# A change to a kernel

A Trainium2 kernel in raw Bass. Each change is traced through the code before it is run; then its result is given, and at the end why.

## The inputs

From the reference program:

~~~python
D_MODEL = 1024
BATCH = 1
SEQ = 512
DEPTH = 2
GRID_W = 64
CTX_LEN = 256
N_EVEN = (DEPTH + 1) // 2
N_ODD = DEPTH // 2
EPS = 1e-6
ML_HEADS = 4
ML_DK = 64
ML_DV = 128
ML_CHUNK = 64
SC_WIDTH = D_MODEL // 2
CONV_K = 3
HYB_SIZES = (ML_HEADS * ML_DK, ML_HEADS * ML_DK, ML_HEADS * ML_DV, ML_HEADS * ML_DV, 4 * ML_HEADS, SC_WIDTH, SC_WIDTH, SC_WIDTH)
HYB_IN = sum(HYB_SIZES)
HYB_OUT = ML_HEADS * ML_DV + SC_WIDTH
ATT_HEADS = 16
KV_HEADS = 4
HEAD_DIM = 64
ATT_IN = (ATT_HEADS + 2 * KV_HEADS) * HEAD_DIM
Q_BLOCK = 128
ROPE_THETA = 10000.0
MLP_HIDDEN = 4 * D_MODEL
D_MIX = D_MODEL
D_POOL = D_MIX // 2
D_SGU = D_MIX // 2
POOL_WINDOWS = (2, 4, 8, 16)
N_POOL_GROUPS = len(POOL_WINDOWS)
POOL_GROUP_DIM = D_POOL // N_POOL_GROUPS
CHUNK = 128
SGU_HEADS = 4
SGU_HEAD_DIM = D_SGU // SGU_HEADS
D_IN = D_POOL + 2 * D_SGU
D_FF = 2816
CONV_WIDTH = 3
N_MOD = 6
DEEPNORM_ALPHA = (2.0 * DEPTH) ** 0.25
DEEPNORM_BETA = (8.0 * DEPTH) ** -0.25
LN_EPS = 1e-5
def setup_inputs(seed=0):
    out = dict(first_inputs(seed))
    for name, value in second_inputs(seed + 1).items():
        if name != "x":
            out[name + "_2"] = value
    return out
def setup_inputs(seed=0):
    import zlib
    import numpy as np
    out = dict(_drawn_inputs(seed))
    spreads = {}
    factors = {'mlstm_norm_g': 4.865, 'q_norm_g': 8.0, 'k_norm_g': 8.0}
    for name, (base, spread) in spreads.items():
        noise = np.random.default_rng([zlib.crc32(name.encode()), seed]).standard_normal(out[name].shape)
        drawn = base * np.exp(spread * noise) if base else spread * noise
        out[name] = __import__('jax').numpy.asarray(drawn.astype(out[name].dtype))
    for name, factor in factors.items():
        out[name] = (out[name] * factor).astype(out[name].dtype)
    return out
~~~

## The kernel

This version passes the check below. Parts that the changes do not touch are left out, as marked.

~~~python
from contextlib import ExitStack
import numpy as np
import concourse.bass as bass
from concourse import mybir
ALU = mybir.AluOpType
ACT = mybir.ActivationFunctionType
AX = mybir.AxisListType
F32 = mybir.dt.float32
F32R = mybir.dt.float32r
P = 128
D = 1024
KD = D // P
NC, NX = 256, 512
NT = NC + NX
TT = NT // P
MH, DK, DV = 4, 64, 128
SCW = 512
HID = 4096
AH, KVH, HD = 16, 4, 64
FF = 2816
SGH = 4
GRID_W = 64
# ... lines 23 to 26 left out
GW = 36
PADW = NT + 4
N_HYB, N_OUT, N_MLP, N_ATT, N_MIX = 25, 8, 64, 12, 12
CH = 8
# ... lines 31 to 51 left out
VEC_AT, VEC_N = dict(_at), _n
C_ID, C_ONE, C_BD, C_ROT, C_MF, C_MB, C_TRI, C_RC = [P * i for i in range(8)]
# ... lines 54 to 72 left out
def wait(eng, sem, at):
    if not isinstance(at, At):
        at = At(at)
    if at.positive():
        eng.wait_ge(sem, at.value())
def build(nc, xin, cvec, wstream, adaw, firstw, vecs_d, consts_d, rope_d, poolw_d, sguw_d, rows_d, out):
    ctx = ExitStack()
    with ctx:
        def sb(name, shape, dt=F32, where=ctx):
            return where.enter_context(nc.sbuf_tensor(name, shape, dt))
        def sem(name):
            return ctx.enter_context(nc.semaphore(name))
        X = sb("X", [P, KD, NT])
# ... lines 86 to 90 left out
        VEC = sb("VEC", [P, VEC_N])
        CON = sb("CON", [P, CON_N])
        Junk = sb("Junk", [P, D])
        MOD = sb("MOD", [P, 2, 2, ADA])
        MRAW = sb("MRAW", [P, 2, 2, ADA])
        GAIN = sb("GAIN", [P, 2, 2, 2, KD])
        OFFS = sb("OFFS", [P, 2, KD])
        LNA = sb("LNA", [P, 4, KD])
# ... lines 99 to 101 left out
        ACOL = sb("ACOL", [P, TT, GW])
        small = sb("small", [P, 56])
        RCOL = small[:, 32:56]
        ident = CON[:, C_ID:C_ID + P]
# ... lines 106 to 112 left out
        HQ = sb("HQ", [P, 2, NT], where=hyb)
        HK = sb("HK", [P, 2, NT], where=hyb)
        p0 = ExitStack()
        FIRST = sb("FIRST", [P, N_FIRST, D], where=p0)
        p0.close()
        HV = sb("HV", [P, TT, MH * DV], where=hyb)
        SO = sb("SO", [P, MH, NT], where=hyb)
        CY = sb("CY", [P, 4, 772], where=hyb)
        RM = sb("RM", [P, NT], where=hyb)
        p1 = ExitStack()
        h0 = [sb("h0_hi", [P, KD, NT], F32R, p1), sb("h0_lo", [P, KD, NT], F32R, p1)]
        rows = [sb(f"rows{i}", [P, NT], where=p1) for i in range(3)]
        p1.close()
        pn = ExitStack()
        NUM = [sb("num_f", [P, MH, NT], where=pn), sb("num_b", [P, MH, NT], where=pn)]
# ... lines 128 to 130 left out
        Mb = sb("Mb", [P, NT], where=p2)
        MD = sb("MD", [P, NT], where=p2)
        DN = sb("DN", [P, NT], where=p2)
        p3 = ExitStack()
        PW = sum(NT - P * i for i in range(TT))
        PB = sb("PB", [P, 2, PW], where=p3)
# ... lines 137 to 144 left out
        att = ExitStack()
        AQ = sb("AQ", [P, 8, NX], where=att)
        AK = sb("AK", [P, 2, NT], where=att)
        AV = sb("AV", [P, TT, KVH * HD], where=att)
        p5 = ExitStack()
        h2 = [sb("h2_hi", [P, KD, NT], F32R, p5), sb("h2_lo", [P, KD, NT], F32R, p5)]
        ROPE = sb("ROPE", [P, 2, NX], where=p5)
        QN = sb("QN", [P, 2, NT], where=p5)
        RT = sb("RT", [P, NX], where=p5)
# ... lines 154 to 161 stand in the diff
        p6.close()
        att.close()
        p7 = ExitStack()
        h3 = [sb("h3_hi", [P, KD, NX], F32R, p7), sb("h3_lo", [P, KD, NX], F32R, p7)]
        hid1 = [sb("hid1_hi", [P, CH, NX], F32R, p7), sb("hid1_lo", [P, CH, NX], F32R, p7)]
        p7.close()
        p8 = ExitStack()
        hs = [sb("hs_hi", [P, KD, NX], F32R, p8), sb("hs_lo", [P, KD, NX], F32R, p8)]
        p9 = ExitStack()
        ms = [sb("ms_hi", [P, KD, NX], F32R, p9), sb("ms_lo", [P, KD, NX], F32R, p9)]
        PAD = 16
        PA = sb("PA", [P, SGH, PAD + NX], where=p9)
        PS = sb("PS", [P, 2, PAD + NX], where=p9)
        PO = sb("PO", [P, NX], where=p9)
        UG = sb("UG", [P, SGH, NX], where=p9)
        VT = sb("VT", [P, 4, NX], where=p9)
        SW = sb("SW", [P, SGH, P], where=p9)
        POW = sb("POW", [P, SGH, P], where=p9)
        ROW = sb("ROW", [P, 3, NX], where=p9)
        p9.close()
        hid2 = [sb("hid2_hi", [P, CH, NX], F32R, p8), sb("hid2_lo", [P, CH, NX], F32R, p8)]
        GP = sb("GP", [P, 2, 2 + NX], where=p8)
        CV = sb("CV", [P, 2, NX], where=p8)
        p8.close()
# ... lines 186 to 191 stand in the diff
        col_sigmoid, col_silu, first_done = map(sem, ("col_sigmoid", "col_silu", "first_done"))
        w_raw = [sem(f"w_raw{i}") for i in range(4)]
        ada_raw = [sem(f"ada_raw{i}") for i in range(2)]
        const_in, c2_in = map(sem, ("const_in", "c2_in"))
        x_in = [sem(f"x_in{i}") for i in range(2)]
        c_in, small_in, late_in, out_dma = map(sem, ("c_in", "small_in", "late_in", "out_dma"))
        w_hi, w_lo, tile_done = map(sem, ("w_hi", "w_lo", "tile_done"))
        tile_free = [sem(f"tile_free{i}") for i in range(2)]
        ada_used, silu_done, silu_ready = map(sem, ("ada_used", "silu_done", "silu_ready"))
        cb_free, mods, vlink = map(sem, ("cb_free", "mods", "vlink"))
        src_ready, hid_ready = map(sem, ("src_ready", "hid_ready"))
        sq_ready, acc_used, std_ready, rstd_ready, nt_ready, nhi_ready = map(
            sem, ("sq_ready", "acc_used", "std_ready", "rstd_ready", "nt_ready", "nhi_ready"))
        col_done, spread_done, var_ready, ln_f_ready = map(sem, ("col_done", "spread_done", "var_ready", "ln_f_ready"))
        gate_step, turned, turn_used = map(sem, ("gate_step", "turned", "turn_used"))
        cu_done, acol_ps, acol_ready = map(sem, ("cu_done", "acol_ps", "acol_ready"))
        m_ps, m_used, md_ready, d_ready, sc_done, p_ready, pv_done, num_used = map(
            sem, ("m_ps", "m_used", "md_ready", "d_ready", "sc_done", "p_ready", "pv_done", "num_used"))
        stab_in, stab_ready, den_read, den_ready, den_spread, den_spread_used, hrstd_ready, chi_ready = map(
            sem, ("stab_in", "stab_ready", "den_read", "den_ready", "den_spread", "den_spread_used", "hrstd_ready",
                  "chi_ready"))
        hsum_ready, hsq_ready, hstat_done, hstd_ready, ht_ready, hhi_ready = map(
            sem, ("hsum_ready", "hsq_ready", "hstat_done", "hstd_ready", "ht_ready", "hhi_ready"))
# ... lines 215 to 223 stand in the diff
            sem, ("v_var", "v_std", "v_normed", "tri_ready", "gated_ps", "gated_ready", "mix_hi"))
        ffconv0, ffconv, ffgelu, ffhi = map(sem, ("ffconv0", "ffconv", "ffgelu", "ffhi"))
        FULL, LAT = (0, NT), (NC, NT)
        def parts(rng):
            return [(0, NC), (NC, NT)] if rng == FULL else [(NC, NT)]
        S_N0, S_MIX, S_N1, S_N2, S_AO, S_N3 = range(6)
        def s_set(l, what):
            return 6 + 3 * l + what
        def freed(eng, t):
# ... lines 233 to 251 left out
        def _(sp):
# ... lines 253 to 255 left out
            for n in range(0, N_FIRST, 3):
                sp.dma_start(FIRST[:, n:n + 3, :], firstw[:, n:n + 3, :]).then_inc(first_in[n // 3], 16)
                if n == 0:
                    sp.dma_start(X[:, 0:4, :], xin[:, 0:4, :]).then_inc(x_in[0], 16)
                if n == 3:
                    sp.dma_start(CON[:, :], consts_d).then_inc(const_in, 16)
                    sp.dma_start(X[:, 4:8, :], xin[:, 4:8, :]).then_inc(x_in[1], 16)
# ... lines 263 to 285 left out
            sp.wait_ge(src_ready, 8 * S_N2 + 1)
            sp.dma_start(ROPE[:, :, :], rope_d).then_inc(late_in, 16)
            stream(T_ATT + 4, T_S)
            for l in range(2):
                t0 = T_S + l * N_S
                stream(t0, t0 + 4)
                sp.wait_ge(src_ready, 8 * s_set(l, 0) + 8)
# ... lines 293 to 296 left out
            for k in range(KD):
                sp.wait_ge(ln_x_ready, 8 * 3 + k + 1)
                sp.dma_start(out[:, k, :], X[:, k, NC:NT]).then_inc(out_dma, 16)
# ... lines 300 to 317 left out
        def _(pe):
# ... lines 319 to 331 left out
            def first_products(t, src, rng, sem, at, kt=KD, between=None):
                lag = 3 if rng == FULL else 4
                for n in range(kt + lag):
                    if between is not None:
                        between(n)
                    for e, k in ((0, n), (1, n - lag)):
# ... lines 338 to 344 left out
                        if e == 0:
                            pe.wait_ge(sem, (at + (k + 1)).value())
# ... lines 347 to 445 left out
            def scores(q, n):
                h, d = q // 2, q % 2
                kb = DK * (h % 2)
# ... lines 449 to 451 left out
                pe.matmul(G[0][:, 512 * (r % 2):512 * (r % 2) + b - a], HK[kb:kb + DK, h // 2, P * i:P * (i + 1)],
                          HQ[kb:kb + DK, h // 2, a:b], start=True, stop=True).then_inc(sc_done, 1)
            def values(q, n):
# ... lines 455 to 462 left out
                pe.matmul(G[1][row:row + 1, NC + a:NC + b], ones[:, 0:1], probs, start=n in (0, 1), stop=n in (2, 7),
                          skip_group_check=True)
# ... lines 465 to 503 left out
            first_products(At(T_HOUT), mixed, FULL, src_ready, At(8 * S_MIX), between=last_head)
# ... lines 505 to 510 left out
            def qk_stats(n, rng):
                pe.wait_ge(qk_sq, n + 1)
                wait(pe, qk_std, n)
                for a, b in parts(rng):
                    last = pe.matmul(ps(B4, a, b), blockones, SQ[:, n % 2, a:b], start=True, stop=True)
                last.then_inc(qk_stat, 1)
            def qk_rotate(n):
# ... lines 518 to 521 left out
                pe.matmul(B6[:, 0:NX], rotate, QN[:, n % 2, NC:NT], start=True, stop=True).then_inc(rot_done, 1)
            for t in range(N_ATT):
                rng = FULL if t < 4 else LAT
                if t == 0:
                    first_products(At(T_ATT), src, FULL, src_ready, At(8 * S_N2))
                elif t > 1:
                    product(At(T_ATT + t), src, rng)
                if 1 <= t < 3:
                    turn(4 + t - 1, 0, TT)
                if t >= 3:
                    qk_stats(t - 3, FULL if t - 3 < 2 else LAT)
                if t >= 4:
                    qk_rotate(t - 4)
# ... lines 535 to 582 stand in the diff
            for m in range(2, KD):
                product(At(T_AOUT + m), src, LAT)
            norm_stats(3, LAT)
            mlp(T_MLP1, h3, hid1, LAT, S_N3, H_M1)
            for l in range(2):
                t0 = T_S + l * N_S
                src = latent(hs)
                def pool_product(g):
                    pe.wait_ge(pooled, 4 * l + g + 1)
# ... lines 592 to 594 left out
                    if g >= 2:
                        pe.wait_ge(src_ready, 8 * s_set(l, 1) + g - 1)
                    pe.matmul(B6[:, 512 * (g % 2):512 * (g % 2) + NX], POW[:, g, :], PO[:, :], start=True,
                              stop=True).then_inc(pool_done, 1)
                def gate_product(h):
# ... lines 600 to 603 left out
                    for c in range(4):
                        last = pe.matmul(B4[:, 512 * (h % 2) + c * P:512 * (h % 2) + (c + 1) * P],
                                         VT[:, c, h * P:(h + 1) * P], SW[:, h, :], start=True, stop=True)
                    last.then_inc(gated_ps, 1)
                for t in range(N_MIX):
                    if t == 0:
                        first_products(At(t0), src, LAT, src_ready, At(8 * s_set(l, 0)))
                    elif t > 1:
                        product(At(t0 + t), src, LAT)
                    if 1 <= t < 5:
# ... lines 614 to 616 left out
                        for i in range(4):
                            last = pe.transpose(B6[:, i * P:(i + 1) * P], T[:, n % 2, i * P:(i + 1) * P], ident)
# ... lines 619 to 627 left out
                first_products(At(t0 + N_MIX), src, LAT, src_ready, At(8 * s_set(l, 1)))
# ... lines 629 to 646 left out
        def _(act):
            def split_hi(t):
                wait(act, w_raw[t % 4], (t // 4 + 1).times(16))
                wait(act, tile_done, t + -1)
                act.activation(Whi[:, t % 2, :], Wraw[:, t % 4, :], ACT.Copy).then_inc(w_hi, 1)
            def evac(t):
                split_hi(t + 2)
            def square(n, k, rng):
# ... lines 655 to 658 left out
                act.activation(dst[:, a:b], X[:, k, a:b], ACT.Square).then_inc(sq_ready, 1)
            def deviation(n, rng):
                c0, c1 = rng[0] // P, rng[1] // P
                act.wait_ge(col_done, n + 1)
                act.activation(RCOL[:, c0:c1], B4[:, c0:c1], ACT.Sqrt, scale=1.0 / D,
                               bias=VEC[:, VEC_AT["eps"]:VEC_AT["eps"] + 1]).then_inc(std_ready, 1)
            def norm(n, rng, par, which):
# ... lines 666 to 668 left out
                for k in range(KD):
                    act.wait_ge(nt_ready, 8 * n + k + 1)
                    for a, b in parts(rng):
                        v = 1 if a == 0 else 0
                        last = act.activation(dst[0][:, k, a - off:b - off], T[:, k % 2, a:b], ACT.Identity,
                                              bias=MOD[:, par, v, which * 24 + k:which * 24 + k + 1])
                    last.then_inc(nhi_ready, 1)
            def mlp(t0, hid, rng, h0_, after):
                a0, b0 = rng
                off = 0 if rng == FULL else NC
                def chunk(i):
                    for j in range(CH):
                        t = At(t0 + j, i, 16)
                        hn = At(h0_ + j, i, CH)
                        evac(t)
                        act.activation(T[:, j % 2, a0:b0], ps(G[t % 2], a0, b0), ACT.Relu).then_inc(
                            tile_free[t % 2], 1)
                        wait(act, hsq2_ready, hn + 1)
                        act.activation(hid[0][:, j, a0 - off:b0 - off], SQ[:, j % 2, a0:b0],
                                       ACT.Copy).then_inc(hidhi_ready, 1)
# ... lines 689 to 718 left out
            for t in range(N_HYB):
                evac(At(t))
                g = ps(G[t % 2], a, b)
                if t == 0:
                    gb = VEC_AT["gate_b"]
                    act.activation(rows[0][0:GW, :], g[0:GW, :], ACT.Identity,
                                   bias=VEC[0:GW, gb:gb + 1]).then_inc(gate_step, 1)
                    act.activation(rows[1][0:GW, :], g[64:64 + GW, :], ACT.Identity,
                                   bias=VEC[64:64 + GW, gb:gb + 1]).then_inc(tile_free[0], 1)
# ... lines 728 to 730 left out
                    act.activation(rows[2][0:GW, :], rows[2][0:GW, :], ACT.Exp, scale=-1.0).then_inc(gate_step, 1)
                    act.wait_ge(gate_step, 3)
                    act.activation(rows[2][0:GW, :], rows[2][0:GW, :], ACT.Ln, bias=1.0).then_inc(gate_step, 1)
                elif t < 3:
                    act.activation(HQ[:, t - 1, :], g, ACT.Copy).then_inc(tile_free[t % 2], 1)
                elif t < 5:
                    act.activation(HK[:, t - 3, :], g, ACT.Copy).then_inc(tile_free[t % 2], 1)
                elif t < 9:
                    n = t - 5
                    wait(act, turned, n - 1)
                    act.activation(T[:, n % 2, 0:NT], g, ACT.Copy).then_inc(tile_free[t % 2], 1)
                elif t < 13:
                    act.activation(SO[:, t - 9, :], g, ACT.Sigmoid).then_inc(tile_free[t % 2], 1)
                elif t < 21 and t % 2 == 1:
                    n = (t - 13) // 2
                    wait(act, cu_done, n - 1)
                    act.activation(SQ[:, n % 2, 0:NT], g, ACT.Copy).then_inc(tile_free[1], 1)
            act.wait_ge(acol_ps, 1)
            act.activation(ACOL[:, :, :], B4[:, 0:TT * GW].rearrange("p (i g) -> p i g", g=GW),
                           ACT.Copy).then_inc(acol_ready, 1)
            act.wait_ge(acol_ready, 1)
            def copy_max(q):
# ... lines 753 to 755 left out
                act.activation(Mb[:, :], ps(B4, 0, NT), ACT.Copy).then_inc(m_used, 1)
            def decays(q):
# ... lines 758 to 760 left out
                for n, (i, a, b, at) in enumerate(pieces(d)):
                    bias = ACOL[:, i, 32 * d + h:32 * d + h + 1]
# ... lines 763 to 777 left out
            def numerator(q):
                act.wait_ge(pv_done, q + 1)
                act.activation(NUM[q % 2][:, q // 2, :], ps(B6, 0, NT), ACT.Copy).then_inc(num_used, 1)
# ... lines 781 to 783 left out
            def head_deviation(h):
                act.wait_ge(hstat_done, h + 1)
                act.activation(RS[:, :], ps(B4, 0, NT), ACT.Sqrt, scale=1.0 / DV,
                               bias=VEC[:, VEC_AT["eps"]:VEC_AT["eps"] + 1]).then_inc(hstd_ready, 1)
            def head_upper(h):
                act.wait_ge(ht_ready, h + 1)
                act.activation(mixa[0][:, h, :], NUM[1][:, h, :], ACT.Copy).then_inc(hhi_ready, 1)
# ... lines 791 to 814 left out
            for j in range(4):
                act.activation(mixb[0][:, j, 0:NC], CY[:, j, 1:1 + NC], ACT.Copy)
                act.activation(mixb[0][:, j, NC:NT], CY[:, j, 3 + NC:3 + NT], ACT.Copy).then_inc(chi_ready, 1)
# ... lines 818 to 838 left out
            for t in range(N_ATT):
                evac(At(T_ATT + t))
                g = G[(T_ATT + t) % 2]
                if t < 2:
                    n = 4 + t
                    wait(act, turned, n - 1)
                    act.activation(T[:, n % 2, 0:NT], ps(g, 0, NT), ACT.Copy).then_inc(
                        tile_free[(T_ATT + t) % 2], 1)
                else:
# ... lines 848 to 852 left out
                    act.activation(T[:, n % 2, a:b], ps(g, a, b), ACT.Copy).then_inc(
# ... lines 854 to 857 left out
                    if n >= 1:
                        a, b = FULL if n - 1 < 2 else LAT
                        act.wait_ge(qk_stat, n)
                        wait(act, qk_n, n - 1)
                        act.activation(RS[:, a:b], ps(B4, a, b), ACT.Sqrt, scale=1.0 / HD,
                                       bias=VEC[:, VEC_AT["eps"]:VEC_AT["eps"] + 1]).then_inc(qk_std, 1)
            act.wait_ge(qk_stat, 10)
            act.wait_ge(qk_n, 9)
# ... lines 866 to 892 stand in the diff
                    freed(act, At(T_AOUT + m - 1))
                    square(3, m - 1, LAT)
            freed(act, At(T_AOUT + KD - 1))
            square(3, KD - 1, LAT)
            norm(3, LAT, 1, 1)
            def enter(k):
                if k == 0:
                    act.wait_ge(mods, 4)
                act.activation(T[:, k % 2, 0:NX], X[:, k, NC:NT], ACT.Identity, scale=GAIN[:, 0, 0, 0, k:k + 1],
                               bias=MOD[:, 0, 0, k:k + 1]).then_inc(ln_f_ready, 1)
                act.activation(hs[0][:, k, :], X[:, k, NC:NT], ACT.Identity, scale=GAIN[:, 0, 0, 0, k:k + 1],
                               bias=MOD[:, 0, 0, k:k + 1]).then_inc(ln_hi_ready, 1)
            mlp(T_MLP1, hid1, LAT, H_M1, enter)
            def layer_norm(n):
                act.wait_ge(var_ready, n + 1)
                act.activation(RCOL[:, 2:6], RCOL[:, 2:6], ACT.Sqrt,
                               bias=VEC[:, VEC_AT["ln_eps"]:VEC_AT["ln_eps"] + 1]).then_inc(std_ready, 1)
                for k in range(KD):
                    act.wait_ge(ln_t_ready, 8 * n + k + 1)
                    if n < 3:
                        scale, bias = GAIN[:, n // 2, 1, n % 2, k:k + 1], OFFS[:, n % 2, k:k + 1]
                        act.activation(hs[0][:, k, :], T[:, k % 2, 0:NX], ACT.Identity, scale=scale,
                                       bias=bias).then_inc(ln_hi_ready, 1)
                        if k >= 2:
                            act.wait_ge(src_ready, 8 * (s_set(n // 2, 2) if n % 2 == 0 else s_set(1, 0)) + k - 1)
                        act.activation(SQ[:, k % 2, 0:NX], T[:, k % 2, 0:NX], ACT.Identity, scale=scale,
                                       bias=bias).then_inc(ln_f_ready, 1)
                    act.activation(X[:, k, NC:NT], T[:, k % 2, 0:NX], ACT.Identity, scale=LNA[:, 0, k:k + 1],
                                   bias=LNA[:, 1, k:k + 1]).then_inc(ln_x_ready, 1)
            for l in range(2):
                t0 = T_S + l * N_S
                def pooled_upper(g):
                    act.wait_ge(pool_done, 4 * l + g + 1)
                    pscale = VEC_AT["pool_scale"] + 4 * l + g
                    act.activation(ms[0][:, g, :], B6[:, 512 * (g % 2):512 * (g % 2) + NX], ACT.Copy,
                                   scale=VEC[:, pscale:pscale + 1]).then_inc(mix_hi, 1)
                for t in range(N_MIX):
                    evac(At(t0 + t))
                    g = ps(G[(t0 + t) % 2], NC, NT)
# ... lines 932 to 938 left out
                    elif t < 8:
                        act.activation(PA[:, t - 4, PAD:PAD + NX], g, ACT.Copy).then_inc(free, 1)
                    else:
                        act.activation(UG[:, t - 8, :], g, ACT.Gelu_apprx_tanh).then_inc(free, 1)
                    if t == 6:
                        act.wait_ge(v_var, l + 1)
                        act.activation(small[:, 24:28], small[:, 16:24].rearrange("p (c s) -> p c s", s=2)[:, :, 1],
                                       ACT.Sqrt, bias=VEC[:, VEC_AT["ln_eps"]:VEC_AT["ln_eps"] + 1]).then_inc(v_std, 1)
# ... lines 947 to 949 left out
                for h in range(SGH):
                    act.wait_ge(gated_ready, 4 * l + h + 1)
                    act.activation(ms[0][:, 4 + h, :], T[:, h % 2, 0:NX], ACT.Copy).then_inc(mix_hi, 1)
# ... lines 953 to 961 left out
                def chunk(i, c0, n_up, last=False):
                    for j in range(n_up):
# ... lines 964 to 966 left out
                        act.activation(GP[:, j % 2, 2:2 + NX], ps(G[t % 2], NC, NT), ACT.Copy).then_inc(
# ... lines 968 to 972 left out
                        act.activation(hid2[0][:, j, :], SQ[:, j % 2, 0:NX], ACT.Copy).then_inc(ffhi, 1)
# ... lines 974 to 987 left out
        def _(dve):
            links = [0]
            def link(ins):
                links[0] += 1
                ins.then_inc(vlink, 1)
                dve.wait_ge(vlink, links[0])
            def split_lo(t):
                wait(dve, w_hi, t + 1)
                dve.tensor_tensor(Wlo[:, t % 2, :], Wraw[:, t % 4, :], Whi[:, t % 2, :].bitcast(F32),
                                  ALU.subtract).then_inc(w_lo, 1)
# ... lines 998 to 1030 left out
            def norm(n, rng, par, which):
# ... lines 1032 to 1035 left out
                dve.reciprocal(RCOL[:, c0:c1], RCOL[:, c0:c1]).then_inc(rstd_ready, 1)
# ... lines 1037 to 1066 left out
            def mlp(t0, hid, rng, h0_, par, ada_layer, ada_par, vectors, before, after):
                a0, b0 = rng
                off = 0 if rng == FULL else NC
                def chunk(i, c0):
# ... lines 1071 to 1077 left out
                    for j in range(CH):
                        t = At(t0 + 16 * c0 + j, i, 16)
                        hn = At(h0_ + CH * c0 + j, i, CH)
# ... lines 1081 to 1189 left out
            def mask_max(q):
# ... lines 1191 to 1193 left out
                dve.tensor_tensor(MD[:, :].rearrange("p (i t) -> p i t", t=P), Mb[:, :].rearrange("p (i t) -> p i t", t=P),
                                  mask.unsqueeze(1).broadcast_to([P, TT, P]), ALU.add).then_inc(md_ready, 1)
# ... lines 1196 to 1209 left out
            def divide(h, d):
# ... lines 1211 to 1213 left out
                dve.tensor_tensor(y, y, ps(B4, 0, NT), ALU.mult).then_inc(den_spread_used, 1)
# ... lines 1215 to 1217 left out
            def invert_std(h, a, b):
                dve.wait_ge(hstd_ready, h + 1)
                dve.reciprocal(RS[:, a:b], RS[:, a:b]).then_inc(hrstd_ready, 1)
# ... lines 1221 to 1225 left out
            def head_lower(h):
                dve.wait_ge(hhi_ready, h + 1)
                dve.tensor_tensor(mixa[1][:, h, :], NUM[1][:, h, :], mixa[0][:, h, :].bitcast(F32),
                                  ALU.subtract).then_inc(src_ready, 1)
            part = NT // 4
# ... lines 1231 to 1261 left out
            for j in range(4):
                dve.wait_ge(chi_ready, j + 1)
                dve.tensor_tensor(mixb[1][:, j, 0:NC], CY[:, j, 1:1 + NC], mixb[0][:, j, 0:NC].bitcast(F32), ALU.subtract)
                dve.tensor_tensor(mixb[1][:, j, NC:NT], CY[:, j, 3 + NC:3 + NT], mixb[0][:, j, NC:NT].bitcast(F32),
                                  ALU.subtract).then_inc(src_ready, 1)
# ... lines 1267 to 1293 left out
            def qk_finish(n):
# ... lines 1295 to 1297 left out
                link(dve.reciprocal(RS[:, a:b], RS[:, a:b]))
# ... lines 1299 to 1306 left out
                if n < 2:
                    dve.tensor_copy(AK[:, n, 0:NC], QN[:, n % 2, 0:NC])
            def qk_turn(n):
                dst = AK[:, n, NC:NT] if n < 2 else AQ[:, n - 2, :]
                link(dve.tensor_tensor(RT[:, :], QN[:, n % 2, NC:NT], ROPE[:, 0, :], ALU.mult))
                dve.wait_ge(rot_done, n + 1)
                link(dve.tensor_tensor(dst, B6[:, 0:NX], ROPE[:, 1, :], ALU.mult))
                dve.tensor_tensor(dst, dst, RT[:, :], ALU.add).then_inc(qk_ready, 1)
            link(dve.tensor_scalar(small[:, 0:1], vec("q_g"), HD ** -0.5, None, ALU.mult))
            for t in range(N_ATT):
                split_lo(At(T_ATT + t + 2))
                if 1 <= t < 3:
                    n = 4 + t - 1
                    dve.wait_ge(turned, n + 1)
                    dve.tensor_copy(AV[:, :, (n - 4) * P:(n - 3) * P],
                                    B6[:, 0:NT].rearrange("p (i c) -> p i c", c=P)).then_inc(turn_used, 1)
                if t == 4:
                    dve.wait_ge(late_in, 16)
                if t >= 3:
                    if t >= 4:
                        qk_turn(t - 4)
                    qk_finish(t - 3)
# ... lines 1329 to 1349 stand in the diff
                    add_squares(3, m - 1, LAT)
            add_squares(3, KD - 1, LAT)
            norm(3, LAT, 1, 1)
            def fold(l):
                add_bias(2 + l, l, 1, 0, ADA)
                link(dve.tensor_scalar(GAIN[:, l, 0, 0, :], MOD[:, l, 0, 8:16], 1.0, None, ALU.add))
                link(dve.tensor_scalar(GAIN[:, l, 0, 1, :], MOD[:, l, 0, 32:40], 1.0, None, ALU.add))
            def fold_norm(n, lng, lnb, ln, nxt, which):
# ... lines 1358 to 1365 left out
            def enter(k):
                dve.wait_ge(ln_f_ready, k + 1)
                dve.wait_ge(ln_hi_ready, k + 1)
                dve.tensor_tensor(hs[1][:, k, :], T[:, k % 2, 0:NX], hs[0][:, k, :].bitcast(F32),
                                  ALU.subtract).then_inc(src_ready, 1)
                dve.tensor_scalar(X[:, k, NC:NT], X[:, k, NC:NT], ALPHA, None, ALU.mult)
# ... lines 1372 to 1381 left out
            def layer_norm(n):
                l = n // 2
                mean, sqs = B4[:, 10:14], B4[:, 2:6]
# ... lines 1385 to 1387 left out
                link(dve.scalar_tensor_tensor(out=RCOL[:, 2:6], in0=sqs, scalar=1.0 / D, in1=RCOL[:, 16:20], op0=ALU.mult,
                                              op1=ALU.subtract))
                dve.tensor_scalar(RCOL[:, 2:6], RCOL[:, 2:6], 0.0, None, ALU.max).then_inc(var_ready, 1)
                dve.wait_ge(std_ready, 4 + n + 1)
                link(dve.reciprocal(RCOL[:, 2:6], RCOL[:, 2:6]))
                dve.tensor_tensor(RCOL[:, 10:14], RCOL[:, 10:14], RCOL[:, 2:6], ALU.mult).then_inc(rstd_ready, 1)
                dve.wait_ge(spread_done, 4 + n + 1)
                def scaled(k):
                    wait(dve, ln_x_ready, 8 * n + k - 1)
                    link(dve.tensor_tensor(T[:, k % 2, 0:NX], X[:, k, NC:NT], ps(B4, NC, NT), ALU.mult))
                    dve.tensor_tensor(T[:, k % 2, 0:NX], T[:, k % 2, 0:NX], ps(B6, NC, NT),
                                      ALU.subtract).then_inc(ln_t_ready, 1)
                scaled(0)
                for k in range(KD):
                    if k + 1 < KD:
                        scaled(k + 1)
                    if n < 3:
                        dve.wait_ge(ln_f_ready, 8 + 8 * n + k + 1)
                        dve.wait_ge(ln_hi_ready, 8 + 8 * n + k + 1)
                        dve.tensor_tensor(hs[1][:, k, :], SQ[:, k % 2, 0:NX], hs[0][:, k, :].bitcast(F32),
                                          ALU.subtract).then_inc(src_ready, 1)
            for l in range(2):
                t0 = T_S + l * N_S
                def pool_tokens(g, w):
# ... lines 1412 to 1423 left out
                    dve.tensor_tensor(PO[:, 0:16], small[:, 0:16], PA[:, g, PAD:PAD + 16], ALU.subtract).then_inc(pooled, 1)
                def pooled_lower(g):
                    dve.wait_ge(mix_hi, 8 * l + g + 1)
                    dve.scalar_tensor_tensor(out=ms[1][:, g, :], in0=B6[:, 512 * (g % 2):512 * (g % 2) + NX],
                                             scalar=vec("pool_scale", 4 * l + g), in1=ms[0][:, g, :].bitcast(F32),
                                             op0=ALU.mult, op1=ALU.subtract).then_inc(src_ready, 1)
                for t in range(N_MIX):
                    split_lo(At(t0 + t + 2))
                    if t == 0:
                        dve.wait_ge(src_ready, 8 * s_set(l, 0) + 8)
# ... lines 1434 to 1439 left out
                    if 1 <= t < 5:
                        n = 4 * l + t - 1
                        dve.wait_ge(v_turned, n + 1)
                        dve.tensor_copy(VT[:, :, (t - 1) * P:t * P],
                                        B6[:, 0:NX].rearrange("p (i c) -> p i c", c=P)).then_inc(v_turn_used, 1)
# ... lines 1445 to 1464 left out
                for h in range(SGH):
                    dve.wait_ge(gated_ps, 4 * l + h + 1)
                    freed(dve, At(t0 + 8 + h))
                    bias = ROW[:, 2, h * P:(h + 1) * P].unsqueeze(1).broadcast_to([P, 4, P])
# ... lines 1469 to 1473 left out
                    dve.tensor_tensor(ms[1][:, 4 + h, :], T[:, h % 2, 0:NX], ms[0][:, 4 + h, :].bitcast(F32),
                                      ALU.subtract).then_inc(src_ready, 1)
# ... lines 1476 to 1486 left out
                def chunk(i, c0, n_up, last=False):
# ... lines 1488 to 1491 left out
                    for j in range(n_up):
# ... lines 1493 to 1502 left out
                        def col(base):
# ... lines 1504 to 1623 left out
def rope():
    half = HD // 2
    inv = np.float32(10000.0) ** (-np.arange(0, half, 2, dtype=np.float32) / np.float32(half))
    t = np.arange(NX)
    row, col = (t // GRID_W).astype(np.float32), (t % GRID_W).astype(np.float32)
# ... lines 1629 to 1650 left out
~~~

## The check

Each version is built for the chip and then run in the instruction-level simulator with its race detector on. The run must end, and the outputs must be finite and agree with the reference within bounds. A version can fail by a data race, a semaphore race, a deadlock, NaN or inf, wrong values, a read of memory that it has not written, or a refusal by the build. The simulator fills memory that was never written with NaN and refuses most reads of bytes that still belong to an earlier tile.

## Change 1, to the kernel above

~~~diff
--- before.py
+++ after.py
@@ -154,8 +154,10 @@
         p5.close()
         p6 = ExitStack()
         ao = [sb("ao_hi", [P, KD, NX], F32R, p6), sb("ao_lo", [P, KD, NX], F32R, p6)]
-        PR = sb("PR", [P, 2, NT], where=p6)
-        PT = sb("PT", [P, 2, TT, NX], where=p6)
+        PR = sb("PR", [P, 4, NT], where=p6)
+        PT = sb("PT", [P, 2, 2 * TT, 2, P], where=p6)
+        RZ = sb("RZ", [P, NX], where=p6)
+        AO = sb("AO", [P, NX], where=p6)
         NM = sb("NM", [P, 64], where=p6)
         ZS = sb("ZS", [P, 64], where=p6)
         ZR = sb("ZR", [P, 64], where=p6)
@@ -186,6 +188,7 @@
         G = [ctx.enter_context(nc.psum_tensor(f"G{i}", [P, 1024], F32)) for i in range(2)]
         B4 = ctx.enter_context(nc.psum_tensor("B4", [P, 1024], F32))
         B6 = ctx.enter_context(nc.psum_tensor("B6", [P, 1024], F32))
+        SB = (G[0], G[1], B4)
         def ps(bank, a, b):
             return bank[:, NC + a:NC + b]
         first_in = [sem(f"first_in{i}") for i in range(N_FIRST // 3)]
@@ -215,9 +218,10 @@
         hsq2_ready, hidhi_ready = map(sem, ("hsq2_ready", "hidhi_ready"))
         qk_sq, qk_stat, qk_std, qk_n, rot_done, qk_ready = map(
             sem, ("qk_sq", "qk_stat", "qk_std", "qk_n", "rot_done", "qk_ready"))
-        as_done, amax_ready, aexp_done, aprob_ready, at_done, at_used, apv_done, ao_hi_ready = map(
-            sem, ("as_done", "amax_ready", "aexp_done", "aprob_ready", "at_done", "at_used", "apv_done",
+        as_done, amax_ready, aexp_done, at_done, at_used_act, at_used_dve, apv_done, ao_hi_ready = map(
+            sem, ("as_done", "amax_ready", "aexp_done", "at_done", "at_used_act", "at_used_dve", "apv_done",
                   "ao_hi_ready"))
+        az_ready, az_done, az_used, apv_used = map(sem, ("az_ready", "az_done", "az_used", "apv_used"))
         ln_hi_ready, ln_x_ready, ln_t_ready = map(sem, ("ln_hi_ready", "ln_x_ready", "ln_t_ready"))
         pooled, pool_done, v_turned, v_turn_used = map(sem, ("pooled", "pool_done", "v_turned", "v_turn_used"))
         v_var, v_std, v_normed, tri_ready, gated_ps, gated_ready, mix_hi = map(
@@ -535,48 +539,73 @@
             qk_stats(9, LAT)
             qk_rotate(8)
             qk_rotate(9)
-            def score(it):
-                j, b, qt = it // 8, it // 2 % 2, 2 * (it // 4 % 2) + it % 2
-                kb = HD * b
-                if it == 0:
+            def scores_of(n):
+                j, qt = n // 4, n % 4
+                if n == 0:
                     pe.wait_ge(qk_ready, 10)
                     pe.wait_ge(tile_free[0], (T_AOUT + 1) // 2)
                     pe.wait_ge(tile_free[1], T_AOUT // 2)
-                wait(pe, aexp_done, it - 1)
-                q = AQ[kb:kb + HD, j, qt * P:(qt + 1) * P]
-                pe.matmul(G[it % 2][:, 0:512], q, AK[kb:kb + HD, j // 4, 0:512], start=True, stop=True)
-                pe.matmul(G[it % 2][:, 512:NT], q, AK[kb:kb + HD, j // 4, 512:NT], start=True,
-                          stop=True).then_inc(as_done, 1)
-            def turn_probs(it):
-                pe.wait_ge(aprob_ready, it + 1)
-                wait(pe, at_used, it)
-                for i in range(TT):
-                    last = pe.transpose(B4[:, i * P:(i + 1) * P], PR[:, it % 2, i * P:(i + 1) * P], ident)
+                wait(pe, aexp_done, 2 * n - 1)
+                for a, b in ((0, 512), (512, NT)):
+                    for e in range(2):
+                        kb = HD * e
+                        last = pe.matmul(SB[(2 * n + e) % 3][:, a:b], AQ[kb:kb + HD, j, qt * P:(qt + 1) * P],
+                                         AK[kb:kb + HD, j // 4, a:b], start=True, stop=True)
+                        if b == NT:
+                            last.then_inc(as_done, 1)
+            def turn_probs(n, part):
+                pe.wait_ge(aexp_done, 2 * n + (1 if part == 0 else 2))
+                if part == 0:
+                    wait(pe, at_used_dve, 2 * n)
+                    wait(pe, az_used, (n - 1) // 4 if n > 4 else 0)
+                elif part == 1:
+                    pe.wait_ge(at_used_act, n + 1)
+                else:
+                    pe.wait_ge(at_used_dve, 2 * n + 1)
+                for u in range(4):
+                    e, i = divmod(4 * part + u, TT)
+                    last = pe.transpose(B6[:, u * P:(u + 1) * P], PR[:, (2 * n + e) % 4, i * P:(i + 1) * P], ident)
                 last.then_inc(at_done, 1)
-            def attend(r, part):
+            def spread_sums(j):
+                pe.wait_ge(az_ready, j + 1)
+                pe.wait_ge(at_used_dve, 2 * min(4 * j + 5, 2 * AH))
+                for qt in range(4):
+                    for e in range(2):
+                        col = 8 * j + 2 * qt + e
+                        last = pe.matmul(B6[HD * e:HD * (e + 1), qt * P:(qt + 1) * P],
+                                         ZR[:, col:col + 1].to_broadcast([P, HD]), ident, start=True, stop=True)
+                last.then_inc(az_done, 1)
+            def attend(r, i):
                 j, half = r // 2, r % 2
-                if part == 0:
-                    pe.wait_ge(at_used, 4 * r + 4)
-                    if half == 0 and j > 1:
-                        pe.wait_ge(src_ready, 8 * S_AO + j - 1)
-                col = 512 * (j % 2) + 2 * P * half
-                for n in range(3 * part, 3 * part + 3):
-                    i, b = n // 2, n % 2
-                    g = 2 * (j // 4) + b
-                    last = pe.matmul(B6[HD * b:HD * (b + 1), col:col + 2 * P], AV[:, i, g * HD:(g + 1) * HD],
-                                     PT[:, r % 2, i, 2 * P * b:2 * P * (b + 1)], start=(i == 0), stop=(i == TT - 1),
-                                     skip_group_check=True)
-                if part == 3:
+                if i == 0:
+                    pe.wait_ge(at_used_dve, 2 * (2 * r + 2))
+                    if half == 0:
+                        wait(pe, apv_used, j)
+                for e in range(2):
+                    g = 2 * (j // 4) + e
+                    last = pe.matmul(B6[HD * e:HD * (e + 1), 512 + 2 * P * half:512 + 2 * P * (half + 1)],
+                                     AV[:, i, g * HD:(g + 1) * HD], PT[:, r % 2, TT * e + i, :, :],
+                                     start=(i == 0), stop=(i == TT - 1), skip_group_check=True)
+                if i == TT - 1:
                     last.then_inc(apv_done, 1)
-            score(0)
-            for it in range(4 * AH):
-                if it + 1 < 4 * AH:
-                    score(it + 1)
-                turn_probs(it)
-                if it >= 4:
-                    attend(it // 4 - 1, it % 4)
-            for part in range(4):
-                attend(AH - 1, part)
+            scores_of(0)
+            for n in range(2 * AH):
+                r, i0 = n // 2 - 1, 3 * (n % 2)
+                if n + 1 < 2 * AH:
+                    scores_of(n + 1)
+                turn_probs(n, 0)
+                if r >= 0:
+                    attend(r, i0)
+                    attend(r, i0 + 1)
+                turn_probs(n, 1)
+                if r >= 0:
+                    attend(r, i0 + 2)
+                turn_probs(n, 2)
+                if n % 4 == 0 and n > 0:
+                    spread_sums(n // 4 - 1)
+            for i in range(TT):
+                attend(AH - 1, i)
+            spread_sums(7)
             pe.wait_ge(aexp_done, 4 * AH)
             src = latent(ao)
             first_products(At(T_AOUT), src, LAT, src_ready, At(8 * S_AO))
@@ -866,27 +895,38 @@
             act.activation(RS[:, NC:NT], ps(B4, NC, NT), ACT.Sqrt, scale=1.0 / HD,
                            bias=VEC[:, VEC_AT["eps"]:VEC_AT["eps"] + 1]).then_inc(qk_std, 1)
             act.wait_ge(qk_ready, 10)
-            for it in range(4 * AH + 1):
-                if it < 4 * AH:
-                    act.wait_ge(amax_ready, it + 1)
-                    wait(act, at_done, it - 1)
-                    act.activation(PR[:, it % 2, :], G[it % 2][:, 0:NT], ACT.Exp, bias=NM[:, it:it + 1],
-                                   accum_out=ZS[:, it:it + 1]).then_inc(aexp_done, 1)
-                if it >= 1:
-                    n = it - 1
-                    hn, qt = n // 4, n % 4
-                    act.wait_ge(at_done, n + 1)
-                    if qt == 0:
-                        wait(act, apv_done, hn - 1)
-                    act.activation(PT[:, hn % 2, :, qt * P:(qt + 1) * P],
-                                   B4[:, 0:NT].rearrange("p (i t) -> p i t", t=P), ACT.Copy).then_inc(at_used, 1)
-                    if n % 8 == 6 and n > 8:
-                        j = n // 8 - 1
-                        act.wait_ge(apv_done, 2 * j + 2)
-                        act.activation(ao[0][:, j, :], B6[:, 512 * (j % 2):512 * (j % 2) + NX],
-                                       ACT.Copy).then_inc(ao_hi_ready, 1)
-            act.wait_ge(apv_done, AH)
-            act.activation(ao[0][:, 7, :], B6[:, 512:1024], ACT.Copy).then_inc(ao_hi_ready, 1)
+            def weigh(e):
+                act.wait_ge(amax_ready, e + 1)
+                if e >= 4:
+                    n = (e - 4) // 2
+                    act.wait_ge(at_done, 3 * n + 2 + e % 2)
+                act.activation(PR[:, e % 4, :], SB[e % 3][:, 0:NT], ACT.Exp, bias=NM[:, e:e + 1],
+                               accum_out=ZS[:, e:e + 1]).then_inc(aexp_done, 1)
+            def keep_sums(j):
+                act.wait_ge(az_done, j + 1)
+                wait(act, apv_used, j)
+                act.activation(RZ[:, :], B6[:, 0:NX], ACT.Copy).then_inc(az_used, 1)
+            def attended_upper(j):
+                act.wait_ge(apv_used, j + 1)
+                act.activation(ao[0][:, j, :], AO[:, :], ACT.Copy).then_inc(ao_hi_ready, 1)
+            weigh(0)
+            weigh(1)
+            for n in range(2 * AH):
+                act.wait_ge(at_done, 3 * n + 1)
+                if n % 2 == 0:
+                    wait(act, apv_done, n // 2 - 1)
+                act.activation(PT[:, n // 2 % 2, 0:4, n % 2, :],
+                               B6[:, 0:NX].rearrange("p (i t) -> p i t", t=P), ACT.Copy).then_inc(at_used_act, 1)
+                if n + 1 < 2 * AH:
+                    weigh(2 * n + 2)
+                    weigh(2 * n + 3)
+                if n % 4 == 0 and n > 0:
+                    keep_sums(n // 4 - 1)
+                if n % 4 == 2 and n > 4:
+                    attended_upper(n // 4 - 1)
+            attended_upper(6)
+            keep_sums(7)
+            attended_upper(7)
             for m in range(KD):
                 split_hi(At(T_AOUT + m + 2))
                 if m:
@@ -1329,21 +1369,42 @@
             qk_turn(8)
             qk_finish(9)
             qk_turn(9)
-            for it in range(4 * AH):
-                dve.wait_ge(as_done, it + 1)
-                dve.tensor_reduce(NM[:, it:it + 1], G[it % 2][:, 0:NT], AX.X, ALU.max, negate=True).then_inc(amax_ready, 1)
-                dve.wait_ge(aexp_done, it + 1)
-                link(dve.reciprocal(ZR[:, it:it + 1], ZS[:, it:it + 1]))
-                dve.tensor_scalar(PR[:, it % 2, :], PR[:, it % 2, :], ZR[:, it:it + 1], None,
-                                  ALU.mult).then_inc(aprob_ready, 1)
-                if it % 8 == 7 and it > 8:
-                    j = it // 8 - 1
-                    dve.wait_ge(ao_hi_ready, j + 1)
-                    dve.tensor_tensor(ao[1][:, j, :], B6[:, 512 * (j % 2):512 * (j % 2) + NX],
-                                      ao[0][:, j, :].bitcast(F32), ALU.subtract).then_inc(src_ready, 1)
-            dve.wait_ge(ao_hi_ready, 8)
-            dve.tensor_tensor(ao[1][:, 7, :], B6[:, 512:1024], ao[0][:, 7, :].bitcast(F32),
-                              ALU.subtract).then_inc(src_ready, 1)
+            def top(e):
+                dve.wait_ge(as_done, e + 1)
+                dve.tensor_reduce(NM[:, e:e + 1], SB[e % 3][:, 0:NT], AX.X, ALU.max, negate=True).then_inc(amax_ready, 1)
+            def invert_sums(j):
+                dve.wait_ge(aexp_done, 8 * j + 8)
+                dve.reciprocal(ZR[:, 8 * j:8 * j + 8], ZS[:, 8 * j:8 * j + 8]).then_inc(az_ready, 1)
+            def attended(j):
+                dve.wait_ge(apv_done, 2 * j + 2)
+                dve.wait_ge(az_used, j + 1)
+                wait(dve, src_ready, 8 * S_AO + j)
+                wait(dve, ao_hi_ready, j)
+                dve.tensor_tensor(AO[:, :], B6[:, NX:2 * NX], RZ[:, :], ALU.mult).then_inc(apv_used, 1)
+            def attended_lower(j):
+                dve.wait_ge(ao_hi_ready, j + 1)
+                dve.tensor_tensor(ao[1][:, j, :], AO[:, :], ao[0][:, j, :].bitcast(F32),
+                                  ALU.subtract).then_inc(src_ready, 1)
+            top(0)
+            top(1)
+            for n in range(2 * AH):
+                if n + 1 < 2 * AH:
+                    top(2 * n + 2)
+                    top(2 * n + 3)
+                for part in (1, 2):
+                    dve.wait_ge(at_done, 3 * n + part + 1)
+                    if n % 2 == 0:
+                        wait(dve, apv_done, n // 2 - 1)
+                    dve.tensor_copy(PT[:, n // 2 % 2, 4 * part:4 * part + 4, n % 2, :],
+                                    B6[:, 0:NX].rearrange("p (i t) -> p i t", t=P)).then_inc(at_used_dve, 1)
+                if n % 4 == 3:
+                    invert_sums(n // 4)
+                if n % 4 == 1 and n > 4:
+                    attended(n // 4 - 1)
+                if n % 4 == 2 and n > 4:
+                    attended_lower(n // 4 - 1)
+            attended(7)
+            attended_lower(7)
             for m in range(KD):
                 add_residual(At(T_AOUT + m), m, LAT, 1, 2)
                 if m:
~~~

### Trace

1. The diff, hunk by hunk.
- Buffers: `PR` goes from 2 to 4 slots, `PT` becomes `[P, 2, 2*TT, 2, P]`, and `RZ` and `AO` `[P, NX]` are new.
- PSUM: `SB = (G[0], G[1], B4)` becomes a three-slot ring.
- Semaphores: `aprob_ready` and `at_used` go. `at_used_act`, `at_used_dve`, `az_ready`, `az_done`, `az_used` and `apv_used` come.
- PE: `scores_of`, `turn_probs` in three parts, `spread_sums`, and `attend` one i at a time.
- ACT: `weigh`, `keep_sums`, `attended_upper`.
- DVE: `top`, `invert_sums`, `attended`, `attended_lower`, and two thirds of the PT copies.

2. Space. Each p6 partition holds ao 32768, PR 12288, PT 24576, RZ 2048, AO 2048 and three 256-byte tables, 74496 bytes in all. The att buffers add 28672, giving 103168. The printed p8 buffers with p9 (hs 32768, ms 32768, PA 8448, PS 4224, PO 2048, UG 8192, VT 8192, SW 2048, POW 2048, ROW 6144) come to 106880 from the same base after `att.close()`. The build has room.

3. Does the score ring overwrite a live slot? Score e takes slot e%3, last used by e-3. `wait(pe, aexp_done, 2 * n - 1)` covers exps 0..2n-2. Score 2n needs 2n-3 and score 2n+1 needs 2n-2, so both are covered. `top` reads before `weigh`, through `amax_ready`. The two row tiles (kb 0 and 64) write different tensors, so they use different banks. B4 was last read by the `RS` Sqrt, which precedes `qk_ready` 10. Closed.

4. PR slots: `weigh(e)` for e=4 waits at_done 2 (parts 0 and 1 of n=0 read e=0). For e=5 it waits 3. For e=63, n=29 and the wait is 90, the last part of n=29, which read e=59. Right.

5. B6 columns 0:512, one bank. Part 0 of n waits `at_used_dve` 2n, part 1 waits `at_used_act` n+1, and part 2 waits `at_used_dve` 2n+1. ACT reads only part 0 and DVE reads parts 1 and 2. `spread_sums(0)` at n=4 waits at_used_dve 10, the last copy of n=4. Part 0 of n=5 waits az_used (5-1)//4 = 1, and at n=9 it waits 2. No overlap.

6. B6 columns 512:1024, the other bank. `attend(2, 0)` waits apv_used 1 and `attend(14, 0)` waits 7. The half-1 start clears bits over the bank. The Trainium skill's PSUM page says `first_mm` clears bits and not data, and half 0 is already complete, so its sums stay. The two e values lie in separate quadrants.

7. Arithmetic: `divmod(4 * part + u, TT)` fills PT index TT*e+i, which `attend` reads with the matching head `2 * (j // 4) + e`. ZR column 8j+2qt+e equals score index 2n+e for n=4j+qt. The spread product gives ZR[t, col] on 64 partitions, and dividing after the value product is the same algebra. `attended` has one PSUM input, which is legal for VectorE.

8. Progress at n=4 and n=5. ACT runs weigh(10) and weigh(11) before keep_sums(0), so PE's `scores_of(6)` (aexp_done 11) passes. DVE's `invert_sums(0)` at n=3 precedes `spread_sums(0)`. `attended(0)` at DVE n=5 needs apv_done 2, given by attend(1, 5) in PE n=5, and az_used 1. No cycle appears.

9. PT reuse: at n=6 ACT and DVE each wait apv_done 2, so attend(1) is done with slot 1. ACT's part 0 data reaches `attend` because PE itself waited `at_used_act` before part 1. Closed.

10. RZ and AO: `keep_sums(1)` waits apv_used 1, after attended(0) read RZ. `attended(j)` waits ao_hi_ready j and src_ready 32+j before rewriting AO. This rests on ao_hi_ready counting exactly one step per j. Does it?

11. Count of `attended_upper` on ACT. In the loop, `if n % 4 == 2 and n > 4: attended_upper(n // 4 - 1)` fires at n = 6, 10, 14, 18, 22, 26, 30, giving j = 0, 1, 2, 3, 4, 5, 6. At n=30, 30//4-1 = 6. After the loop stand `attended_upper(6)`, `keep_sums(7)`, `attended_upper(7)`. So j=6 runs twice, and ao_hi_ready reaches 7 at n=30, 8 at the second j=6, and 9 at j=7.

12. DVE's side. `attended_lower` fires in the loop for the same j = 0..6 (n=30 gives 6), and after it only `attended(7)` and `attended_lower(7)` remain. So DVE does not repeat 6.

13. First consequence: the second `attended_upper(6)` writes `ao[0][:, 6, :]`, which DVE's `attended_lower(6)` reads at n=30. What orders the write after that read? The repeat waits only apv_used 7, from DVE n=29. ACT's n=31 wait, at_done 94, follows PE part 0 of n=31, which needs at_used_dve 62. That is the last copy of DVE n=30, issued before `attended_lower(6)`. ACT does no `weigh` at n=31. Nothing covers the subtraction's read, so read and rewrite are unordered, even though the bytes written are equal.

14. Second consequence, at the end. `attended(7)` waits az_used 8, from `keep_sums(7)`, which stands after the repeat in ACT's queue. By then ao_hi_ready is already 8. `attended(7)` writes AO and raises apv_used to 8. `attended_lower(7)` then does `dve.wait_ge(ao_hi_ready, j + 1)`, a wait for 8 already met by the repeat. It reads `ao[0][:, 7, :]` while ACT's `attended_upper(7)`, released by that same apv_used 8, is still to write it. Nothing orders the two.

15. The same early pass removes the only wait between DVE's write of AO in `attended(7)` and its read in `attended_lower(7)`. The VectorE page warns that back-to-back instructions without a semaphore can read stale data. Column 7 of ao_hi may at that moment also hold old h2 bytes. PE is then told by src_ready 40 that slice 7 is ready, although the upper half may not be.

16. Weighing. The rest of the pipeline traced clean. The duplicated call leaves two unordered pairs on `ao[0]`, slices 6 and 7, and both exist on every schedule because no semaphore path joins them. A stale or wrong value, or a read of an earlier tile's bytes at slice 7, would be a result of the same missing order. All ao_hi_ready increments come from ACT in queue order, so a semaphore race is less apt. The forecast is a data race on ao_hi between ACT and DVE.

Verdict before the run: it fails with a data race (chance of passing: 4 in 100).

### Result

The version failed with a data race.

~~~text
RaceCondition: Single-core race (core 0)
WRITE(ao_hi) without proper synchronization with prior op READ(ao_hi) which is DVE instruction #963, but this WRITE is only synchronized with DVE instructions through #962.
Prior Instruction I-14050 : DVE TensorTensor wait:S[ao_hi_ready]>=7 out=[dt.float32r@ao_lo_set+3072:[[4096, 128], [1, 512]]] in=[dt.float32@AO_set:[[512, 128], [1, 512]], dt.float32@ao_hi_set+3072:[[4096, 128], [1, 512]]] op=AluOpType.subtract  update:S[src_ready]++1
Current Instruction I-10726 : ACT Activation wait:S[apv_used]>=7 out=[dt.float32r@ao_hi_set+3072:[[4096, 128], [1, 512]]] in=[dt.float32@AO_set:[[512, 128], [1, 512]], 0, 1, 0] func=ActivationFunctionType.Copy  update:S[ao_hi_ready]++1
~~~

## Trying a fix

Step 13 found it: READ(ao_hi), DVE #963 in I-14050 at `ao_hi_set+3072`, is `attended_lower(6)`. I-10726, waiting `apv_used>=7`, is the `attended_upper(6)` after the loop, ordered only through #962. Slice 6 needs one ACT write; removing the extra call also cures slice 7.

~~~diff
--- before.py
+++ after.py
@@ -925,5 +925,4 @@
                 if n % 4 == 2 and n > 4:
                     attended_upper(n // 4 - 1)
-            attended_upper(6)
             keep_sums(7)
             attended_upper(7)
~~~

The loop raises `ao_hi_ready` to 7 at n=30 and `attended_upper(7)` alone raises it to 8, so `attended_lower(7)` waits for its own slice. `keep_sums(7)` needs `apv_used` 7, already given at DVE n=29, so no cycle forms. No buffer or count elsewhere changes. The remaining risk is a second fault hidden behind this race, in unprinted lines or in numerics; it looks small. Chance of passing: 92 in 100.

The patched version passed the check.

The pass confirms that removing the call after ACT's loop ends the reported race, and no further fault shows in the simulator; the patched version was not run on a chip. It does not separately show the slice 7 fault, which no run reported. The patch cures the fault: each slice is written once and `ao_hi_ready` ends at 8. It gives up no overlap and no part of the change.

## Why change 1 failed

The rule, from the message and the code, is that a rewrite must be ordered after its readers, and a count can stand for an index only if each index raises it exactly as often as the wait's arithmetic allows for, here once. Before the change each slice of `ao[0]` was written once: ACT's loop ended with j=6 and its tail wrote only slice 7.

The slice 6 rewrite copies the same AO values, but a chip would still likely be harmed (not run), through the early pass at slice 7 of steps 14 and 15.

The trace in hindsight. Steps 11 and 13 decided it: the repeat for j=6, then the missing order against DVE's subtract. Recounts agree: 30//4-1 is 6, at_done 94 is 3 x 31 + 1, and at_used_dve 62 is 2 x 31. Step 16's count of two unordered pairs on `ao[0]` is short: PE's `first_products` waits only for src_ready 39 before it uses slice 6, and no printed wait orders that read against the repeat. The first run settles the slice 6 pair with DVE. The second fault, in steps 14 and 15, was not reported by it. The patched version does not have it, as 8 then comes only from `attended_upper(7)`.

To carry over. When a software-pipelined loop is rewritten with calls after it, list the indices the loop already handled on each engine and compare them with the tail. A repeated call both rewrites a buffer its reader may still hold and pushes a counting semaphore one ahead.
